# A change to a kernel

A Trainium2 kernel in raw Bass. Each change is traced through the code before it is run; then its result is given, and at the end why.

## The inputs

From the reference program:

~~~python
D_MODEL = 1024
BATCH = 1
SEQ = 512
DEPTH = 2
N_A_LAYERS = DEPTH // 2
N_B_LAYERS = DEPTH - N_A_LAYERS
CONV_WIDTH = 2 * D_MODEL
CONV_KERNEL = 31
N_HEADS = 16
QK_NOPE_DIM = 128
QK_ROPE_DIM = 64
V_HEAD_DIM = 128
KV_LORA_RANK = D_MODEL // 4
Q_LORA_RANK = D_MODEL // 2
ROPE_THETA = 10000.0
Q_BLOCK = 128
LN_EPS = 1e-5
RMS_EPS = 1e-6
MASK_VALUE = -1e30
kernel_name = "yoco_conformer_conv_mla_deepnorm"
_drawn_inputs = setup_inputs
def setup_inputs(seed: int = 0) -> dict:
    key = jax.random.key(seed)
    ks = jax.random.split(key, 20)
    f32 = jnp.float32
    beta = (8.0 * DEPTH) ** -0.25
    E = CONV_WIDTH
    HV = N_HEADS * V_HEAD_DIM
    def dense(k, shape, fan_in, scale=1.0):
        return jax.random.normal(k, shape, f32) * (scale * fan_in ** -0.5)
    def gain(k, shape):
        return 1.0 + 0.02 * jax.random.normal(k, shape, f32)
    def small(k, shape):
        return 0.02 * jax.random.normal(k, shape, f32)
    return {
        "x": jax.random.normal(ks[0], (BATCH, SEQ, D_MODEL), f32),
        "positions": jnp.broadcast_to(jnp.arange(SEQ, dtype=jnp.int32), (BATCH, SEQ)),
        "ln_g": gain(ks[1], (DEPTH, D_MODEL)),
        "ln_b": small(ks[2], (DEPTH, D_MODEL)),
        "a_w_in": dense(ks[3], (N_A_LAYERS, D_MODEL, 3 * E), D_MODEL),
        "a_b_in": small(ks[4], (N_A_LAYERS, 3 * E)),
        "a_conv_w": dense(ks[5], (N_A_LAYERS, CONV_KERNEL, E), CONV_KERNEL),
        "a_conv_b": small(ks[6], (N_A_LAYERS, E)),
        "a_norm_g": gain(ks[7], (N_A_LAYERS, E)),
        "a_norm_b": small(ks[8], (N_A_LAYERS, E)),
        "a_w_out": dense(ks[9], (N_A_LAYERS, E, D_MODEL), E, beta),
        "a_b_out": small(ks[10], (N_A_LAYERS, D_MODEL)),
        "kv_w_down": dense(ks[11], (D_MODEL, KV_LORA_RANK + QK_ROPE_DIM), D_MODEL),
        "kv_norm_g": gain(ks[12], (KV_LORA_RANK,)),
        "kv_w_uk": dense(ks[13], (KV_LORA_RANK, N_HEADS, QK_NOPE_DIM), KV_LORA_RANK),
        "kv_w_uv": dense(ks[14], (KV_LORA_RANK, N_HEADS, V_HEAD_DIM), KV_LORA_RANK),
        "b_w_in": dense(ks[15], (N_B_LAYERS, D_MODEL, Q_LORA_RANK + HV), D_MODEL),
        "b_q_norm_g": gain(ks[16], (N_B_LAYERS, Q_LORA_RANK)),
        "b_w_uq": dense(ks[17], (N_B_LAYERS, Q_LORA_RANK, N_HEADS, QK_NOPE_DIM + QK_ROPE_DIM), Q_LORA_RANK),
        "b_w_out": dense(ks[18], (N_B_LAYERS, HV, D_MODEL), HV, beta),
    }
def setup_inputs(seed=0):
    import zlib
    import numpy as np
    out = dict(_drawn_inputs(seed))
    spreads = {}
    factors = {'a_b_in': 8.0,
     'a_conv_b': 8.0,
     'a_norm_g': 8.0,
     'a_norm_b': 8.0,
     'a_b_out': 4.085,
     'kv_norm_g': 8.0,
     'b_q_norm_g': 8.0}
    for name, (base, spread) in spreads.items():
        noise = np.random.default_rng([zlib.crc32(name.encode()), seed]).standard_normal(out[name].shape)
        drawn = base * np.exp(spread * noise) if base else spread * noise
        out[name] = __import__('jax').numpy.asarray(drawn.astype(out[name].dtype))
    for name, factor in factors.items():
        out[name] = (out[name] * factor).astype(out[name].dtype)
    return out
~~~

## The kernel

This version passes the check below. Parts that the changes do not touch are left out, as marked.

~~~python
from contextlib import ExitStack
import numpy as np
import concourse.bass as bass
from concourse import mybir
F32 = mybir.dt.float32
F32R = mybir.dt.float32r
I32 = mybir.dt.int32
ALU = mybir.AluOpType
ACT = mybir.ActivationFunctionType
P = 128
BANK = 512
DEPTH = 2
D_MODEL = 1024
SEQ = 512
CONV_WIDTH = 2 * D_MODEL
TAPS = 31
PAD = TAPS - 1
N_HEADS = 16
NOPE = 128
ROPE = 64
# ... lines 21 to 28 left out
SM_SCALE = float((NOPE + ROPE) ** -0.5)
# ... lines 30 to 35 left out
PAIRS = N_HEADS // 2
# ... lines 37 to 52 left out
UK = QR + KQ * 2 * ROPE
# ... lines 54 to 69 left out
def wait(eng, semaphore, value):
    if not isinstance(value, int) or value > 0:
        eng.wait_ge(semaphore, value)
def trunk_kernel(nc, x, positions, ln_g, ln_b, a_w_in, a_b_in, a_conv_w, a_conv_b, a_norm_g,
# ... lines 74 to 85 left out
    with ExitStack() as ctx:
        def sem(name):
            return ctx.enter_context(nc.semaphore(name))
# ... lines 89 to 94 left out
        def at(name, base, offset_words, shape, dtype=F32):
            return nc.alloc_sbuf_tensor_at(name, shape, dtype, offset=base + 4 * offset_words)
# ... lines 97 to 101 left out
        TILE = SEQ
        reg_x = region(8 * TILE)
        reg_xt = region(16 * TILE)
        reg_u = region(CT * (SEQ + PAD))
# ... lines 106 to 108 left out
        reg_e = region(4 * TILE)
# ... lines 110 to 144 left out
        u = at("u", reg_u, 0, [P, CT, SEQ + PAD])
# ... lines 146 to 156 left out
        g_hi = at("g_hi", reg_u, 0, [P, CT, SEQ], F32R)
        g_lo = at("g_lo", reg_z, 0, [P, CT, SEQ], F32R)
        csum = at("csum", reg_e, 0, [P, SEQ])
        vsum = at("vsum", reg_e, TILE, [P, SEQ])
        vsum_odd = at("vsum_odd", reg_e, 2 * TILE, [P, SEQ])
        tap_product = [at(f"tap_product{i}", reg_e, (2 + i) * TILE, [P, SEQ]) for i in range(2)]
# ... lines 163 to 174 left out
        b_newton = at("b_newton", reg_xt, 15 * TILE, [P, SEQ])
        b_rstd = at("b_rstd", reg_e, 0, [P, 2, SEQ])
        cq_hi = at("cq_hi", reg_u, 0, [P, KQ, SEQ], F32R)
        cq_lo = at("cq_lo", reg_u, 4 * TILE, [P, KQ, SEQ], F32R)
        ckv_hi = at("ckv_hi", reg_u, 8 * TILE, [P, KV, SEQ], F32R)
        ckv_lo = at("ckv_lo", reg_u, 10 * TILE, [P, KV, SEQ], F32R)
        kr_hi = at("kr_hi", reg_u, 12 * TILE, [P, SEQ], F32R)
        kr_lo = at("kr_lo", reg_u, 13 * TILE, [P, SEQ], F32R)
        qr_raw = at("qr_raw", reg_u, 14 * TILE, [P, SEQ])
        qr_swap = at("qr_swap", reg_u, 15 * TILE, [P, SEQ])
        gate = at("gate", reg_z, 0, [P, N_HEADS, SEQ])
        k_hi = [at(f"k_hi{i}", reg_acc, (0 + i) * TILE, [P, SEQ], F32R) for i in range(2)]
        k_lo = [at(f"k_lo{i}", reg_acc, (2 + i) * TILE, [P, SEQ], F32R) for i in range(2)]
        q_hi = [at(f"q_hi{i}", reg_acc, (4 + i) * TILE, [P, SEQ], F32R) for i in range(2)]
# ... lines 189 to 196 stand in the diff
            return [at(f"{name}{slot}_{n}", base, offset, [P, hi - lo], F32R)
                    for n, ((base, offset), (lo, hi)) in enumerate(zip(places, BUNDLE_PARTS))]
        FIRST = 2
        bundle_hi = [bundle_tiles("bundle_hi", i, [(reg_w, i * BUNDLE), (reg_w, i * BUNDLE + UK)])
                     for i in range(2)]
        bundle_lo = [bundle_tiles("bundle_lo", i, [(reg_w, (2 + i) * BUNDLE), (reg_w, (2 + i) * BUNDLE + UK)])
                     for i in range(2)]
        bundle_hi.append(bundle_tiles("bundle_hi", FIRST, [(reg_x, 2 * (BUNDLE - UK)), (reg_x, 0)]))
        bundle_lo.append(bundle_tiles("bundle_lo", FIRST, [(reg_xt, 8 * TILE + BUNDLE), (reg_x, BUNDLE - UK)]))
        def piece(parts, lo, hi):
            n = 0 if hi <= UK else 1
            return parts[n][:, lo - BUNDLE_PARTS[n][0]:hi - BUNDLE_PARTS[n][0]]
        score_order = (3, 2, 1, 0)
# ... lines 210 to 213 left out
        fg_hi = [at(f"fg_hi{i}", reg_u, i * TILE, [P, SEQ], F32R) for i in range(4)]
        fg_lo = [at(f"fg_lo{i}", reg_u, (4 + i) * TILE, [P, SEQ], F32R) for i in range(4)]
        bank = [ctx.enter_context(nc.psum_tensor(f"bank{i}", [P, BANK], F32)) for i in range(8)]
        x_landed = [sem(f"x_landed{r}") for r in range(RT)]
        small_landed = sem("small_landed")
        w_landed = [sem(f"w_landed{i}") for i in range(RAW_SLOTS)]
        w_hi_ready, w_lo_ready, w_used = sem("w_hi_ready"), sem("w_lo_ready"), sem("w_used")
        ident_ready, consts_ready = sem("ident_ready"), sem("consts_ready")
        vec_turned, taps_turned, vec_ready = sem("vec_turned"), sem("taps_turned"), sem("vec_ready")
        taps_hi_ready, taps_lo_ready, taps_ready = sem("taps_hi_ready"), sem("taps_lo_ready"), sem("taps_ready")
        x_turned, xt_hi_ready, xt_lo_ready = sem("x_turned"), sem("xt_hi_ready"), sem("xt_lo_ready")
        table_step, angles_ready, rope_ready = sem("table_step"), sem("angles_ready"), sem("rope_ready")
        evacuated = sem("evacuated")
        u_ready, pad_ready = sem("u_ready"), sem("pad_ready")
        diag_hi_ready, diag_lo_ready = sem("diag_hi_ready"), sem("diag_lo_ready")
        cu_hi_ready, cu_lo_ready = sem("cu_hi_ready"), sem("cu_lo_ready")
        pe_conv_done, pe_conv_kept = sem("pe_conv_done"), sem("pe_conv_kept")
        product_ready, product_added = sem("product_ready"), sem("product_added")
        tap_done, csum_done, sums_cleared = sem("tap_done"), sem("csum_done"), sem("sums_cleared")
        mean_done, centered, squared, vsum_done, vsum_odd_done, var_done = (
            sem("mean_done"), sem("centered"), sem("squared"), sem("vsum_done"), sem("vsum_odd_done"),
            sem("var_done"))
        var_ready, rstd_cols_ready, rstd_diag_ready, rstd_spread, rstd_ready, stat_step = (
            sem("var_ready"), sem("rstd_cols_ready"), sem("rstd_diag_ready"), sem("rstd_spread"), sem("rstd_ready"),
            sem("stat_step"))
        scaled, silu_done, gated, g_hi_ready, g_lo_ready = (
            sem("scaled"), sem("silu_done"), sem("gated"), sem("g_hi_ready"), sem("g_lo_ready"))
        res_landed, res_scaled, res_ready = sem("res_landed"), sem("res_scaled"), sem("res_ready")
        y_done, y_step, var_row_ready, rstd_row_ready, rstd_step, row_ready = (
            sem("y_done"), sem("y_step"), sem("var_row_ready"), sem("rstd_row_ready"),
            sem("rstd_step"), sem("row_ready"))
        h_turned, ht_copied, ht_hi_ready, ht_lo_ready, ht_lo_pool = (
            sem("h_turned"), sem("ht_copied"), sem("ht_hi_ready"), sem("ht_lo_ready"), sem("ht_lo_pool"))
        b_step, b_sum_done, b_var_ready, b_std_ready, b_rstd_ready = (
            sem("b_step"), sem("b_sum_done"), sem("b_var_ready"),
            sem("b_std_ready"), sem("b_rstd_ready"))
        lat_scaled, lat_hi_ready, lat_lo_ready = sem("lat_scaled"), sem("lat_hi_ready"), sem("lat_lo_ready")
        k_swapped = sem("k_swapped")
# ... lines 252 to 259 stand in the diff
        prob_turned, pt_hi_ready, pt_lo_ready, pv_done, gate_ready = (
            sem("prob_turned"), sem("pt_hi_ready"), sem("pt_lo_ready"), sem("pv_done"), sem("gate_ready"))
        ln_rows_landed = sem("ln_rows_landed")
        stored = sem("stored")
        SMALL_DMAS = 9
        SHARED_TILE = 2
        SHARES = (1, 1, 3, 5)
        assert sum(SHARES) * (ROUNDS - 1) == TAPS - 1 and sum(SHARES) % 2 == 0
        MEAN_AT, VAR_AT = 11, 14
        PROJ_BANK = (7, 5, 6, 7, 5, 5, 6)
        SQUARE_STEPS = (2 * KV - 1, 2 * KV - 1 + 2 * KQ - 1)
        def landed_value(c):
            extra = 16 if isinstance(c, int) and c >= ROPE_CHUNK and (c - ROPE_CHUNK) % RAW_SLOTS == 0 else 0
            return 16 * (c // RAW_SLOTS + 1) + extra
# ... lines 274 to 276 left out
        def heads_loop(eng, step):
            with eng.Fori(0, ROUNDS - 1) as g:
# ... lines 279 to 284 left out
        def _(sp):
            def raw_free(c):
                wait(sp, w_hi_ready, c - RAW_SLOTS + 1)
                wait(sp, w_lo_ready, c - RAW_SLOTS + 1)
            def load_columns(c, slot, source, column, n=P):
                sp.dma_start(w_raw[slot][:].rearrange("p (k m) -> p k m", m=P),
# ... lines 291 to 296 left out
            for r in range(RT):
                sp.dma_start(x_in[:, r, :], x_rows[:, r, :]).then_inc(x_landed[r], 16)
# ... lines 299 to 301 left out
            sp.dma_start(taps_raw[:], a_conv_w[0]).then_inc(small_landed, 16)
            for row, vector, n in ((V_BIN, a_b_in, 3 * CT), (V_CONVB, a_conv_b, CT),
                                   (V_NG, a_norm_g, CT), (V_NB, a_norm_b, CT), (V_QG, b_q_norm_g, KQ)):
                sp.dma_start(vec_raw[row:row + n, :], vector.rearrange("a (n p) -> (a n) p", p=P)
                             ).then_inc(small_landed, 16)
            sp.dma_start(vec_raw[V_KVG:V_KVG + KV, :], kv_norm_g.rearrange("(n p) -> n p", p=P)
                         ).then_inc(small_landed, 16)
            sp.dma_start(freq[:], rope_freq).then_inc(small_landed, 16)
            sp.dma_start(pos_int[:], positions.broadcast_to([P, SEQ])).then_inc(small_landed, 16)
            load_value_gate(0, 1)
            with sp.Fori(1, ROUNDS) as j:
                load_value_gate(j)
            with sp.Fori(0, ROUNDS) as j:
# ... lines 315 to 317 left out
            def load_output_a(k):
                raw_free(OUT0 + k)
                sp.dma_start(w_raw[k % 2][:], w_out_a[k]).then_inc(w_landed[k % 2], 16)
            for k in range(SLOTS):
                load_output_a(k)
            sp.wait_ge(w_used, OUT0)
            sp.dma_start(res[:], x_rows).then_inc(res_landed, 16)
            sp.dma_start(ln_rows[:, 0, :], ln_g[0:1, :].broadcast_to([P, D_MODEL])).then_inc(res_landed, 16)
            sp.dma_start(ln_rows[:, 1, :], ln_b[0:1, :].broadcast_to([P, D_MODEL])).then_inc(res_landed, 16)
            sp.dma_start(ln_rows[:, 2, :], a_b_out.broadcast_to([P, D_MODEL])).then_inc(res_landed, 16)
            for k in range(SLOTS, CT):
                load_output_a(k)
            for n in range(LATENTS):
# ... lines 331 to 334 left out
                elif n == KV:
                    halves = w_raw[c % 2][:].rearrange("p (k b m) -> p b k m", b=2, m=ROPE)
                    for b in range(2):
                        sp.dma_start(halves[:, b], w_down[:, :, KV_RANK:KV_RANK + ROPE]
# ... lines 339 to 344 left out
            sp.wait_ge(evacuated, OUT0 + KV + 1)
            for b in range(4):
                sp.dma_start(k_swap[32 * b:32 * b + 32, :], lat[32 * (b ^ 1):32 * (b ^ 1) + 32, KV, :]
                             ).then_inc(k_swapped, 16)
            with sp.Fori(1, ROUNDS - 1) as j:
# ... lines 350 to 352 left out
            def load_bundle(p):
                wait(sp, bundle_hi_ready, 2 * p)
                wait(sp, bundle_lo_ready, 2 * p)
                for off, source in ((UK, w_uk), (UV, w_uv)):
                    sp.dma_start(bundle_raw[:, off:off + KV * 2 * NOPE].rearrange("p (k m) -> p k m", k=KV),
                                 source[:, :, bass.ds(p * 2 * NOPE, 2 * NOPE)]).then_inc(bundle_landed, 16)
                for e in range(2):
                    qn = bundle_raw[:, QN:BUNDLE].rearrange("p (k e m) -> p e k m", k=KQ, e=2)
                    qr = bundle_raw[:, QR:UK].rearrange("p (k e m) -> p e k m", k=KQ, e=2)
                    sp.dma_start(qn[:, e], w_uq[:, :, bass.ds(2 * p + e, 1), 0:NOPE].rearrange("p k o m -> p k (o m)")
                                 ).then_inc(bundle_landed, 16)
                    sp.dma_start(qr[:, e], w_uq[:, :, bass.ds(2 * p + e, 1), NOPE:NOPE + ROPE].rearrange("p k o m -> p k (o m)")
                                 ).then_inc(bundle_landed, 16)
            def swap_rotary(p):
                sp.wait_ge(qr_kept, p + 1)
                for b in range(4):
                    sp.dma_start(qr_swap[32 * b:32 * b + 32, :], qr_raw[32 * (b ^ 1):32 * (b ^ 1) + 32, :]
                                 ).then_inc(q_swapped, 16)
            for i in range(N_HEADS - ROUND, N_HEADS):
                if i == N_HEADS - 2:
                    sp.wait_ge(lat_scaled, LATENTS)
# ... lines 374 to 385 stand in the diff
                raw_free(c)
                sp.dma_start(w_raw[c % 2][:], w_out_b[k]).then_inc(w_landed[c % 2], 16)
                if k == 1:
                    sp.wait_ge(pv_done, N_HEADS)
                    sp.dma_start(ln_rows_b[:, 0, :], ln_g[1:2, :].broadcast_to([P, D_MODEL])
                                 ).then_inc(ln_rows_landed, 16)
                    sp.dma_start(ln_rows_b[:, 1, :], ln_b[1:2, :].broadcast_to([P, D_MODEL])
                                 ).then_inc(ln_rows_landed, 16)
            for r in range(RT):
                for half in range(HALVES):
                    cols = slice(half * BANK, (half + 1) * BANK)
                    sp.wait_ge(row_ready, HALVES * (RT + r) + half + 1)
                    sp.dma_start(out_rows[:, r, cols], res[:, r, cols]).then_inc(stored, 16)
            sp.wait_ge(stored, 16 * RT * HALVES)
        @block.gpsimd
        def _(pool):
# ... lines 402 to 413 left out
            def split_lo(c, raw, slot):
                pool.wait_ge(w_hi_ready, c + 1)
                wait(pool, w_used, c - SLOTS + 1)
                nc.gpsimd.tensor_tensor(w_lo[slot][:], w_raw[raw][:], w_hi[slot][:].bitcast(F32),
                                        ALU.subtract).then_inc(w_lo_ready, 1)
# ... lines 419 to 450 left out
            def conv_input_lo(j):
                pool.wait_ge(cu_hi_ready, j)
                nc.gpsimd.tensor_tensor(cu_lo[:], u[:, bass.ds(ROUND * j - 1, 1), :].rearrange("p o n -> p (o n)"),
                                        cu_hi[:].bitcast(F32), ALU.subtract).then_inc(cu_lo_ready, 1)
# ... lines 455 to 459 left out
            with pool.Fori(1, ROUNDS) as j:
# ... lines 461 to 493 left out
            def turned_lo(q):
                r, half = q // 2, q % 2
                cut = (slice(None), slice(4 * half, 4 * half + 4), slice(r * P, (r + 1) * P))
                pool.wait_ge(ht_hi_ready, q + 1)
                pool.wait_ge(ht_copied, q + 1)
                nc.gpsimd.tensor_tensor(ht_lo[cut], ht_copy[:, q, :].rearrange("p (k n) -> p k n", k=4),
                                        ht_hi[cut].bitcast(F32), ALU.subtract).then_inc(ht_lo_pool, 1)
            def split_bundle_lo(p, slot, part):
                lo, hi = BUNDLE_PARTS[part]
                pool.wait_ge(bundle_hi_ready, 2 * p + part + 1)
                nc.gpsimd.tensor_tensor(bundle_lo[slot][part][:], bundle_raw[:, lo:hi],
                                        bundle_hi[slot][part][:].bitcast(F32), ALU.subtract
                                        ).then_inc(bundle_lo_ready, 1)
            rstd_of_row(0, 0)
            rstd_of_row(1, 1)
            turned_lo(0)
            rstd_of_row(2, 2)
            turned_lo(1)
            turned_lo(2)
            turned_lo(3)
            split_lo(LAT0, LAT0 % 2, LAT0 % SLOTS)
            rstd_of_row(3, 3)
            for c in range(LAT0 + 1, FIN0):
                split_lo(c, c % 2, c % SLOTS)
                if c == FIN0 - 3:
                    split_bundle_lo(0, FIRST, 0)
            split_bundle_lo(0, FIRST, 1)
            def rotate(p, slot):
                pool.wait_ge(q_swapped, 64 * (p + 1))
                nc.gpsimd.tensor_tensor(qr_raw[:], qr_raw[:], cos[:], ALU.mult).then_inc(rope_step, 1)
# ... lines 524 to 532 stand in the diff
            with pool.Fori(0, PAIRS // 2 - 1) as i:
                for e in range(2):
                    rotate(2 * i + e + 1, (e + 1) % 2)
                    for part in range(2):
                        split_bundle_lo(2 * i + e + 2, e, part)
            rotate(PAIRS - 1, (PAIRS - 1) % 2)
            pool.wait_ge(proj_done, 7 * PAIRS)
            for k in range(CT):
                c = FIN0 + k
                split_lo(c, c % 2, c % SLOTS)
            for r in range(RT):
                rstd_of_row(RT + r, r)
        @block.scalar
        def _(act):
            def split_hi(c, raw, slot, landed):
                act.wait_ge(w_landed[raw], landed)
                wait(act, w_used, c - SLOTS + 1)
                nc.scalar.activation(w_hi[slot][:], w_raw[raw][:], ACT.Copy).then_inc(w_hi_ready, 1)
            def keep_value_gate(t, s):
                wait(act, u_ready, t - 1)
                act.wait_ge(w_used, 2 * t + 1)
                nc.scalar.activation(val[s % 2][:], bank[2 * s % 4][:], ACT.Identity,
                                     bias=vec[:, bass.ds(V_BIN + t, 1)]).then_inc(evacuated, 1)
# ... lines 556 to 575 left out
            def tap_times_u(k, slot):
                bias = {"bias": vec[:, V_CONVB + SHARED_TILE:V_CONVB + SHARED_TILE + 1]} if isinstance(k, int) and k == 0 else {}
                wait(act, product_added, k)
                nc.scalar.activation(tap_product[slot][:], u[:, SHARED_TILE, bass.ds(k, SEQ)],
                                     ACT.Identity if bias else ACT.Copy,
                                     scale=conv_w[:, bass.ds(k + SHARED_TILE * TAPS, 1)], **bias).then_inc(product_ready, 1)
            def conv_matrices(j, part):
                if part == 0:
                    act.wait_ge(w_used, 2 * ROUND * j - 1)
                for k in range(*((0, TAPS // 2) if part == 0 else (TAPS // 2, TAPS))):
                    nc.scalar.activation(
                        diag_lo[:, k, :], ident[:], ACT.Copy,
                        scale=conv_w_lo[:, bass.ds(j * (ROUND * TAPS) - TAPS + k, 1)].bitcast(F32)
                    ).then_inc(diag_lo_ready, 1)
            def conv_input_hi(j):
                act.wait_ge(u_ready, ROUND * j)
                nc.scalar.activation(cu_hi[:], u[:, bass.ds(ROUND * j - 1, 1), :].rearrange("p o n -> p (o n)"),
                                     ACT.Copy).then_inc(cu_hi_ready, 1)
# ... lines 594 to 598 left out
            for q in range(2 * RT):
                r, half = q // 2, q % 2
                act.wait_ge(x_turned, q + 1)
                nc.scalar.activation(xt_hi[:, 4 * half:4 * half + 4, r * P:(r + 1) * P],
                                     bank[q % 4][:].rearrange("p (k n) -> p k n", k=4), ACT.Copy
# ... lines 604 to 607 left out
            nc.scalar.activation(conv_w_hi[:], bank[4][:, 0:CT * TAPS], ACT.Copy).then_inc(taps_hi_ready, 1)
            act.wait_ge(vec_turned, 1)
            nc.scalar.activation(vec[:], bank[5][:, 0:V_ALL], ACT.Copy).then_inc(vec_ready, 1)
# ... lines 611 to 622 left out
            with act.Fori(1, ROUNDS) as j:
# ... lines 624 to 632 left out
            def square(t):
                act.wait_ge(centered, t + 1)
                wait(act, (vsum_done, vsum_odd_done)[t % 2], t // 2 - 1)
# ... lines 636 to 641 left out
            def branch_hi(k):
                act.wait_ge(gated, k + 1)
                nc.scalar.activation(g_hi[:, k, :], acc[:, k, :], ACT.Copy).then_inc(g_hi_ready, 1)
# ... lines 645 to 660 left out
            nc.scalar.activation(rstd_a[:], bank[7][:], ACT.Copy).then_inc(rstd_ready, 1)
# ... lines 662 to 670 left out
            for k in range(SLOTS, CT):
                output_split(k)
                if 5 <= k < 5 + RT:
                    r = k - 5
                    act.wait_ge(res_landed, 64)
                    nc.scalar.activation(res[:, r, :], res[:, r, :], ACT.Copy, scale=ALPHA
                                         ).then_inc(res_scaled, 1)
            act.wait_ge(g_lo_ready, CT)
            for q in range(2 * RT):
# ... lines 680 to 684 left out
                nc.scalar.activation(ht_hi[:, 4 * half:4 * half + 4, r * P:(r + 1) * P],
                                     bank[q][:].rearrange("p (k n) -> p k n", k=4), ACT.Copy
                                     ).then_inc(ht_hi_ready, 1)
                if q < RT:
                    nc.scalar.activation(ht_copy[:, q, :], bank[q][:], ACT.Copy).then_inc(ht_copied, 1)
            def keep_latent(n):
                act.wait_ge(w_used, LAT0 + n + 1)
                nc.scalar.activation(lat[:, n, :], bank[n % 4][:], ACT.Copy).then_inc(evacuated, 1)
            def keep_gate(i):
                act.wait_ge(w_used, BZ0 + i + 1)
                nc.scalar.activation(gate[:, i, :], bank[(LATENTS + i) % 4][:], ACT.Silu).then_inc(evacuated, 1)
            def latent_hi(m, out_ap, in_ap):
                act.wait_ge(lat_scaled, m + 1)
                nc.scalar.activation(out_ap, in_ap, ACT.Copy).then_inc(lat_hi_ready, 1)
            def split_bundle_hi(p, slot, part):
                lo, hi = BUNDLE_PARTS[part]
                act.wait_ge(bundle_landed, 96 * (p + 1))
                wait(act, proj_done, 7 * (p - 1))
                nc.scalar.activation(bundle_hi[slot][part][:], bundle_raw[:, lo:hi], ACT.Copy
# ... lines 704 to 714 stand in the diff
                    m = n - SLOTS
                    if m < LATENTS:
                        keep_latent(m)
                    else:
                        keep_gate(m - LATENTS)
                split_hi(c, c % 2, c % SLOTS, landed_value(c))
                if n == LATENTS + 7:
                    act.wait_ge(b_var_ready, 2)
                    nc.scalar.activation(b_std[:], b_var[:], ACT.Sqrt).then_inc(b_std_ready, 1)
                if n == LATENTS + 10:
                    for k in range(KV):
                        latent_hi(k, ckv_hi[:, k, :], lat[:, k, :])
                    latent_hi(KV, kr_hi[:], lat[:, KV, :])
# ... lines 728 to 738 left out
            def keep_values(p, slot):
                for half in range(2):
                    act.wait_ge(proj_done, 7 * p + half + 2)
                    nc.scalar.activation(v_hi[slot][:, 2 * half:2 * half + 2, :],
                                         bank[PROJ_BANK[1 + half]][:].rearrange("p (t n) -> p t n", t=2), ACT.Copy
                                         ).then_inc(proj_hi_ready, 1)
            def keep_head(p, e):
                for n, tile in ((0, k_hi), (1, q_hi)):
                    act.wait_ge(proj_done, 7 * p + 3 + 2 * e + n + 1)
                    nc.scalar.activation(tile[e][:], bank[PROJ_BANK[3 + 2 * e + n]][:], ACT.Copy
# ... lines 749 to 757 left out
            def transposed_hi(h):
                for g, (from_bank, group, _) in enumerate(turn_groups):
                    act.wait_ge(prob_turned, 3 * h + g + 1)
                    for b, first in group:
                        nc.scalar.activation(pt_hi[:, 0:b + 1, b * P:(b + 1) * P],
                                             bank[from_bank][:, first:first + (b + 1) * P].rearrange(
                                                 "p (k n) -> p k n", k=b + 1), ACT.Copy).then_inc(pt_hi_ready, 1)
# ... lines 765 to 774 left out
            def head(g, s):
                h = ROUND * g + s
                exps(h)
                if s % 2 == 1:
                    p = 2 * g + (s + 1) // 2
                    if not isinstance(p, int) or p < PAIRS:
# ... lines 781 to 783 left out
                    if not isinstance(p, int) or p < PAIRS - 1:
                        for part in range(2):
                            split_bundle_hi(p + 1, ((s + 1) // 2 + 1) % 2, part)
                else:
                    keep_head(2 * g + s // 2, 1)
                    p = 2 * g + s // 2 + 1
                    if not isinstance(p, int) or p < PAIRS:
# ... lines 791 to 794 left out
            act.wait_ge(proj_done, 7 * PAIRS)
            for k in range(CT):
# ... lines 797 to 799 left out
                wait(act, w_used, c - SLOTS + 1)
                nc.scalar.activation(fg_hi[k % 4][:], gate[:, k, :], ACT.Copy).then_inc(g_hi_ready, 1)
        @block.vector
        def _(dve):
            nc.vector.memset(csum[:], 0.0).then_inc(sums_cleared, 1)
            nc.vector.memset(vsum[:], 0.0).then_inc(sums_cleared, 1)
            for q in range(2 * RT):
                r, half = q // 2, q % 2
                dve.wait_ge(xt_hi_ready, q + 1)
                cut = (slice(None), slice(4 * half, 4 * half + 4), slice(r * P, (r + 1) * P))
                nc.vector.tensor_tensor(xt_lo[cut], bank[q % 4][:].rearrange("p (k n) -> p k n", k=4),
                                        xt_hi[cut].bitcast(F32), ALU.subtract).then_inc(xt_lo_ready, 1)
# ... lines 812 to 832 left out
            nc.vector.tensor_tensor(conv_w_lo[:], bank[4][:, 0:CT * TAPS], conv_w_hi[:].bitcast(F32),
                                    ALU.subtract).then_inc(taps_lo_ready, 1)
# ... lines 835 to 856 left out
            def add_to_csum(t, n):
                wait(dve, csum_done, n)
# ... lines 859 to 878 left out
            with dve.Fori(1, ROUNDS - 1) as j:
# ... lines 880 to 884 left out
            for t in range(CT + 2):
# ... lines 886 to 889 left out
                if t >= 2 and t % 2 == 0:
                    dve.wait_ge(squared, t - 1)
                    wait(dve, vsum_done, t // 2 - 1)
# ... lines 893 to 917 left out
            def branch_lo(t):
                dve.wait_ge(g_hi_ready, t + 1)
                nc.vector.tensor_tensor(g_lo[:, t, :], acc[:, t, :], g_hi[:, t, :].bitcast(F32), ALU.subtract
# ... lines 921 to 928 left out
            def row_norm(n, r, rows, scale, meanwhile=None):
                halves = [res[:, r, half * BANK:(half + 1) * BANK] for half in range(HALVES)]
                cols = [slice(half * BANK, (half + 1) * BANK) for half in range(HALVES)]
# ... lines 932 to 943 left out
                for half in range(HALVES):
                    nc.vector.scalar_tensor_tensor(out=halves[half], in0=halves[half], scalar=mean_var[:, r, 0:1],
                                                   in1=rows[:, 0, cols[half]], op0=ALU.subtract, op1=ALU.mult
                                                   ).then_inc(y_step, 1)
                dve.wait_ge(rstd_row_ready, n + 1)
                for half in range(HALVES):
                    dve.wait_ge(y_step, 6 * n + 5 + half)
                    nc.vector.scalar_tensor_tensor(out=halves[half], in0=halves[half], scalar=rstd_row[:, r, 1:2],
                                                   in1=rows[:, 1, cols[half]], op0=ALU.mult, op1=ALU.add
                                                   ).then_inc(row_ready, 1)
            dve.wait_ge(res_ready, RT)
            def turned_lo(r):
                for q in (2 * r, 2 * r + 1):
                    cut = (slice(None), slice(4 * (q % 2), 4 * (q % 2) + 4), slice(r * P, (r + 1) * P))
                    dve.wait_ge(ht_hi_ready, q + 1)
                    nc.vector.tensor_tensor(ht_lo[cut], bank[q][:].rearrange("p (k n) -> p k n", k=4),
                                            ht_hi[cut].bitcast(F32), ALU.subtract).then_inc(ht_lo_ready, 1)
# ... lines 961 to 998 left out
            for m in range(LATENTS):
                dve.wait_ge(lat_hi_ready, m + 1)
                hi, lo = ((ckv_hi[:, m, :], ckv_lo[:, m, :]) if m < KV else (kr_hi[:], kr_lo[:]) if m == KV
                          else (cq_hi[:, m - KV - 1, :], cq_lo[:, m - KV - 1, :]))
                nc.vector.tensor_tensor(lo, lat[:, m, :], hi.bitcast(F32), ALU.subtract).then_inc(lat_lo_ready, 1)
            def mask_scores(h):
                for i, b in enumerate(score_order):
                    n = (b + 1) * P
                    dve.wait_ge(scores_done, RT * h + i + 1)
                    nc.vector.memset(waited[:, b:b + 1], 0.0)
                    nc.vector.tensor_tensor_reduce(prob[:, prob_at[b] * P:prob_at[b] * P + n], bank[i % 2][:, 0:n],
                                                   mask[:, SEQ - n:SEQ], 1.0, MAX_START, ALU.add, ALU.max,
                                                   top[:, b:b + 1]).then_inc(masked, 1)
                    if i % 2 == 1:
                        dve.wait_ge(masked, RT * h + i + 1)
                        nc.vector.tensor_scalar(neg_top[:, b:b + 2], top[:, b:b + 2], -SM_SCALE, None, ALU.mult
                                                ).then_inc(neg_top_ready, 1)
            def normalise(h):
                for half, blocks in enumerate((score_order[:2], score_order[2:])):
                    dve.wait_ge(exp_done, RT * h + 2 * half + 2)
                    pair = slice(min(blocks), min(blocks) + 2)
                    nc.vector.reciprocal(inv_denom[:, pair], denom[:, pair]).then_inc(inv_ready, 1)
                    dve.wait_ge(inv_ready, 2 * h + half + 1)
                    for b in blocks:
                        block_ = prob[:, prob_at[b] * P:(prob_at[b] + b + 1) * P]
                        nc.vector.tensor_scalar(block_, block_, inv_denom[:, b:b + 1], None, ALU.mult
                                                ).then_inc(prob_ready, 1)
            def pair_lo(p, slot):
                for half in range(2):
                    dve.wait_ge(proj_hi_ready, 6 * p + half + 1)
                    cut = (slice(None), slice(2 * half, 2 * half + 2), slice(None))
                    nc.vector.tensor_tensor(v_lo[slot][cut], bank[PROJ_BANK[1 + half]][:].rearrange("p (t n) -> p t n", t=2),
                                            v_hi[slot][cut].bitcast(F32), ALU.subtract).then_inc(proj_lo_ready, 1)
            def head_lo(p, e):
                for n, (hi, lo) in enumerate(((k_hi, k_lo), (q_hi, q_lo))):
                    dve.wait_ge(proj_hi_ready, 6 * p + 2 + 2 * e + n + 1)
                    nc.vector.tensor_tensor(lo[e][:], bank[PROJ_BANK[3 + 2 * e + n]][:], hi[e][:].bitcast(F32),
                                            ALU.subtract).then_inc(proj_lo_ready, 1)
            def transposed_lo(h):
                n = 0
                for from_bank, group, _ in turn_groups:
                    n += len(group)
                    dve.wait_ge(pt_hi_ready, RT * h + n)
                    for b, first in group:
                        cut = (slice(None), slice(0, b + 1), slice(b * P, (b + 1) * P))
                        nc.vector.tensor_tensor(pt_lo[cut], bank[from_bank][:, first:first + (b + 1) * P].rearrange(
                            "p (k n) -> p k n", k=b + 1), pt_hi[cut].bitcast(F32), ALU.subtract
                        ).then_inc(pt_lo_ready, 1)
            def gate_head(h):
                dve.wait_ge(pv_done, h + 1)
                tile = gate[:, bass.ds(h, 1), :].rearrange("p o n -> p (o n)")
                nc.vector.tensor_tensor(tile, bank[4][:], tile, ALU.mult).then_inc(gate_ready, 1)
            dve.wait_ge(consts_ready, 4)
            dve.wait_ge(w_used, FIN0)
            pair_lo(0, 0)
            head_lo(0, 0)
            head_lo(0, 1)
            mask_scores(0)
            normalise(0)
            pair_lo(1, 1)
            transposed_lo(0)
            def head(g, s):
                h = ROUND * g + s
                mask_scores(h)
                if s % 2 == 1:
                    normalise(h)
                    p = 2 * g + (s + 1) // 2
                    if not isinstance(p, int) or p < PAIRS:
                        head_lo(p, 0)
                    gate_head(h - 1)
                else:
                    gate_head(h - 1)
                    normalise(h)
                    head_lo(2 * g + s // 2, 1)
                    p = 2 * g + s // 2 + 1
                    if not isinstance(p, int) or p < PAIRS:
                        pair_lo(p, (s // 2 + 1) % 2)
                transposed_lo(h)
            dve.wait_ge(evacuated, OUT0 + LATENTS + N_HEADS)
            heads_loop(dve, head)
            gate_head(N_HEADS - 1)
            for k in range(CT):
                dve.wait_ge(g_hi_ready, CT + k + 1)
                nc.vector.tensor_tensor(fg_lo[k % 4][:], gate[:, k, :], fg_hi[k % 4][:].bitcast(F32), ALU.subtract
                                        ).then_inc(g_lo_ready, 1)
# ... lines 1084 to 1087 left out
        def _(pe):
# ... lines 1089 to 1096 left out
            for r in range(RT):
                pe.wait_ge(x_landed[r], 16)
                for half in range(2):
                    q = 2 * r + half
                    wait(pe, xt_lo_ready, q - 3)
# ... lines 1102 to 1113 left out
            def columns(c, slot, out_bank, bank_free, hi, lo):
                pe.wait_ge(w_hi_ready, c + 1)
                pe.wait_ge(w_lo_ready, c + 1)
                wait(pe, evacuated, bank_free)
# ... lines 1118 to 1139 left out
            with pe.Fori(1, ROUNDS) as j:
# ... lines 1141 to 1158 left out
            def output_projection(c0, hi, lo, ring, banks_free, after=None):
                def tile(k, r, half):
                    c = c0 + k
                    cut = slice(r * P, (r + 1) * P)
                    cols = slice(half * BANK, (half + 1) * BANK)
                    return product(bank[2 * r + half][:],
                                   [(hi(k)[:, cut], lo(k)[:, cut], w_hi[c % SLOTS][:, cols], w_lo[c % SLOTS][:, cols])],
# ... lines 1166 to 1216 left out
            most, rest = slice(0, (RT - 1) * P), slice((RT - 1) * P, SEQ)
            def latent(n, cut):
# ... lines 1219 to 1221 left out
                parts = [(w_hi[c % SLOTS][:, k * P:(k + 1) * P], w_lo[c % SLOTS][:, k * P:(k + 1) * P],
                          ht_hi[:, k, cut], ht_lo[:, k, cut]) for k in range(KD)]
                return product(bank[n][:, cut], parts, True, True)
# ... lines 1225 to 1246 left out
            with pe.Fori(1, ROUNDS - 1) as j:
                gate_round(j)
            def project_pair(p, slot):
                bh, bl = bundle_hi[slot], bundle_lo[slot]
                pe.wait_ge(bundle_lo_ready, 2 * p + 1)
                wait(pe, proj_lo_ready, 6 * p - 3)
                cols = [(QR + k * 2 * ROPE, QR + (k + 1) * 2 * ROPE) for k in range(KQ)]
# ... lines 1254 to 1256 left out
                for half in range(2):
                    wait(pe, proj_lo_ready, 6 * p - 1 + half)
                    for t in range(2):
                        cut = slice((2 * half + t) * P, (2 * half + t + 1) * P)
                        last = product(bank[PROJ_BANK[1 + half]][:, t * 2 * V_DIM:(t + 1) * 2 * V_DIM],
                                       [(ckv_hi[:, k, cut], ckv_lo[:, k, cut], piece(bh, *cols[k]), piece(bl, *cols[k]))
                                        for k in range(KV)], True, True)
                    last.then_inc(proj_done, 1)
            def project_head(p, e, slot):
                bh, bl = bundle_hi[slot], bundle_lo[slot]
                pe.wait_ge(bundle_lo_ready, 2 * p + 2)
                if e == 0:
                    pe.wait_ge(qr_kept, p + 1)
                else:
                    pe.wait_ge(proj_lo_ready, 6 * p + 4)
                cols = [(UK + k * 2 * NOPE + e * NOPE, UK + k * 2 * NOPE + (e + 1) * NOPE) for k in range(KV)]
                product(bank[PROJ_BANK[3 + 2 * e]][:],
                        [(piece(bh, *cols[k]), piece(bl, *cols[k]), ckv_hi[:, k, :], ckv_lo[:, k, :]) for k in range(KV)],
                        True, True).then_inc(proj_done, 1)
                pe.wait_ge(proj_lo_ready, 6 * p + 1 + e)
                cols = [(QN + k * 2 * NOPE + e * NOPE, QN + k * 2 * NOPE + (e + 1) * NOPE) for k in range(KQ)]
                product(bank[PROJ_BANK[4 + 2 * e]][:],
                        [(piece(bh, *cols[k]), piece(bl, *cols[k]), cq_hi[:, k, :], cq_lo[:, k, :]) for k in range(KQ)],
# ... lines 1280 to 1287 stand in the diff
                    wait(pe, masked, RT * h + i - 1)
# ... lines 1289 to 1297 stand in the diff
                    for b, first in group:
                        for k in range(b + 1):
                            last = nc.tensor.transpose(bank[to_bank][:, first + k * P:first + (k + 1) * P],
                                                       prob[:, (prob_at[b] + k) * P:(prob_at[b] + k + 1) * P],
                                                       ident[:])
                    last.then_inc(prob_turned, 1)
            def attend(h, e, slot):
                pe.wait_ge(pt_lo_ready, RT * (h + 1))
                wait(pe, gate_ready, h)
                cols = slice(e * V_DIM, (e + 1) * V_DIM)
                for k in range(RT):
                    last = product(bank[4][:, k * P:], [(v_hi[slot][:, k, cols], v_lo[slot][:, k, cols],
                                                        pt_hi[:, k, k * P:], pt_lo[:, k, k * P:])],
                                   k == 0, k == RT - 1)
# ... lines 1312 to 1322 left out
            def head(g, s):
                h = ROUND * g + s
                scores(h, 2 * g + s // 2, s % 2, (s // 2) % 2)
                if s % 2 == 1:
                    p = 2 * g + (s + 1) // 2
                    if not isinstance(p, int) or p < PAIRS:
                        project_head(p, 0, ((s + 1) // 2) % 2)
                    attend(h - 1, (s - 1) % 2, ((s - 1) // 2) % 2)
                else:
# ... lines 1332 to 1334 left out
                    if not isinstance(p, int) or p < PAIRS:
# ... lines 1336 to 1344 left out
def kernel(**inputs):
# ... lines 1346 to 1351 left out
    pair = _np.arange(0, ROPE, 2, dtype=_np.float32) / _np.float32(ROPE)
    table = _np.ones((P, 2), _np.float32)
    table[:, 0] = _np.tile(_np.power(_np.float32(ROPE_THETA), -pair), 4)
    table[:, 1] = _np.tile(_np.repeat(_np.array([-1.0, 1.0], _np.float32), ROPE // 2), 2)
# ... lines 1356 to 1361 left out
~~~

## The check

Each version is built for the chip and then run in the instruction-level simulator with its race detector on. The run must end, and the outputs must be finite and agree with the reference within bounds. A version can fail by a data race, a semaphore race, a deadlock, NaN or inf, wrong values, a read of memory that it has not written, or a refusal by the build. The simulator fills memory that was never written with NaN and refuses most reads of bytes that still belong to an earlier tile.

## Change 1, to the kernel above

~~~diff
--- before.py
+++ after.py
@@ -189,8 +189,10 @@
         q_lo = [at(f"q_lo{i}", reg_acc, (6 + i) * TILE, [P, SEQ], F32R) for i in range(2)]
         v_hi = [at(f"v_hi{i}", reg_acc, (8 + 2 * i) * TILE, [P, RT, 2 * V_DIM], F32R) for i in range(2)]
         v_lo = [at(f"v_lo{i}", reg_acc, (12 + 2 * i) * TILE, [P, RT, 2 * V_DIM], F32R) for i in range(2)]
-        qr_hi = [at(f"qr_hi{i}", reg_e, i * TILE, [P, SEQ], F32R) for i in range(2)]
-        qr_lo = [at(f"qr_lo{i}", reg_e, (2 + i) * TILE, [P, SEQ], F32R) for i in range(2)]
+        qr_lo = at("qr_lo", reg_u, 15 * TILE, [P, SEQ], F32R)
+        qr_stack = [[at(f"qr_stack{i}_{e}", reg_e, (2 * i + e) * TILE, [P, SEQ], F32R) for e in range(2)]
+                    for i in range(2)]
+        head_rows = (slice(0, ROPE), slice(ROPE, 2 * ROPE))
         bundle_raw = at("bundle_raw", reg_xt, 8 * TILE, [P, BUNDLE])
         prob_at = [0, 1, 3, 6]
         def bundle_tiles(name, slot, places):
@@ -252,8 +254,9 @@
         bundle_landed, bundle_hi_ready, bundle_lo_ready = (
             sem("bundle_landed"), sem("bundle_hi_ready"), sem("bundle_lo_ready"))
         proj_done, proj_hi_ready, proj_lo_ready = sem("proj_done"), sem("proj_hi_ready"), sem("proj_lo_ready")
-        qr_kept, q_swapped, rope_step, qr_rotated, qr_hi_ready, qr_lo_ready = (
-            sem("qr_kept"), sem("q_swapped"), sem("rope_step"), sem("qr_rotated"), sem("qr_hi_ready"), sem("qr_lo_ready"))
+        qr_kept, q_swapped, rope_step, qr_rotated, qr_hi_ready, qr_split, qr_lo_ready = (
+            sem("qr_kept"), sem("q_swapped"), sem("rope_step"), sem("qr_rotated"), sem("qr_hi_ready"),
+            sem("qr_split"), sem("qr_lo_ready"))
         scores_done, masked, neg_top_ready, exp_done, inv_ready, prob_ready = (
             sem("scores_done"), sem("masked"), sem("neg_top_ready"), sem("exp_done"),
             sem("inv_ready"), sem("prob_ready"))
@@ -374,12 +377,21 @@
                     load_bundle(0)
                 raw_free(BZ0 + i)
                 load_columns(None, (BZ0 + i) % 2, w_in_b, Q_RANK + i * P)
+            def move_rotary_lo(p, slot):
+                sp.wait_ge(qr_split, 2 * p + 2)
+                for e in range(2):
+                    sp.dma_start(qr_stack[slot][e][head_rows[1 - e], :].bitcast(F32), qr_lo[head_rows[e], :].bitcast(F32)
+                                 ).then_inc(qr_lo_ready, 16)
             load_bundle(1)
             swap_rotary(0)
-            with sp.Fori(1, PAIRS - 1) as p:
-                load_bundle(p + 1)
-                swap_rotary(p)
+            move_rotary_lo(0, 0)
+            with sp.Fori(0, PAIRS // 2 - 1) as i:
+                for e in range(1, 3):
+                    load_bundle(2 * i + e + 1)
+                    swap_rotary(2 * i + e)
+                    move_rotary_lo(2 * i + e, e % 2)
             swap_rotary(PAIRS - 1)
+            move_rotary_lo(PAIRS - 1, (PAIRS - 1) % 2)
             sp.wait_ge(proj_done, 7 * PAIRS)
             for k in range(CT):
                 c = FIN0 + k
@@ -524,9 +536,11 @@
                 nc.gpsimd.tensor_tensor(qr_swap[:], qr_swap[:], sin[:], ALU.mult).then_inc(rope_step, 1)
                 pool.wait_ge(rope_step, 2 * p + 2)
                 nc.gpsimd.tensor_tensor(qr_raw[:], qr_raw[:], qr_swap[:], ALU.add).then_inc(qr_rotated, 1)
-                pool.wait_ge(qr_hi_ready, p + 1)
-                nc.gpsimd.tensor_tensor(qr_lo[slot][:], qr_raw[:], qr_hi[slot][:].bitcast(F32), ALU.subtract
-                                        ).then_inc(qr_lo_ready, 1)
+                for e in range(2):
+                    rows = head_rows[e]
+                    pool.wait_ge(qr_hi_ready, 2 * p + e + 1)
+                    nc.gpsimd.tensor_tensor(qr_lo[rows, :], qr_raw[rows, :], qr_stack[slot][e][rows, :].bitcast(F32),
+                                            ALU.subtract).then_inc(qr_split, 1)
             rotate(0, 0)
             for part in range(2):
                 split_bundle_lo(1, 1, part)
@@ -704,11 +718,14 @@
                                      ).then_inc(bundle_hi_ready, 1)
             def keep_rotary(p):
                 act.wait_ge(proj_done, 7 * p + 1)
-                wait(act, qr_lo_ready, p)
+                wait(act, qr_lo_ready, 32 * p)
                 nc.scalar.activation(qr_raw[:], bank[PROJ_BANK[0]][:], ACT.Copy).then_inc(qr_kept, 1)
             def rotary_hi(p, slot):
                 act.wait_ge(qr_rotated, p + 1)
-                nc.scalar.activation(qr_hi[slot][:], qr_raw[:], ACT.Copy).then_inc(qr_hi_ready, 1)
+                for e in range(2):
+                    rows = head_rows[e]
+                    nc.scalar.activation(qr_stack[slot][e][rows, :], qr_raw[rows, :], ACT.Copy
+                                         ).then_inc(qr_hi_ready, 1)
             for n in range(SLOTS, LATENTS + N_HEADS):
                 c = LAT0 + n
                 if n >= SLOTS:
@@ -1280,8 +1297,7 @@
                         True, True).then_inc(proj_done, 1)
             def scores(h, p, e, slot):
                 pe.wait_ge(proj_lo_ready, 6 * p + 4 + 2 * e)
-                pe.wait_ge(qr_lo_ready, p + 1)
-                half = slice(e * ROPE, (e + 1) * ROPE)
+                half, stack = head_rows[e], qr_stack[slot][e]
                 for i, b in enumerate(score_order):
                     n = (b + 1) * P
                     cut = slice(b * P, n)
@@ -1289,9 +1305,12 @@
                     if i == 1:
                         wait(pe, pt_lo_ready, RT * h - 2)
                     product(bank[i % 2][:, 0:n],
-                            [(q_hi[e][:, cut], q_lo[e][:, cut], k_hi[e][:, 0:n], k_lo[e][:, 0:n]),
-                             (qr_hi[slot][half, cut], qr_lo[slot][half, cut], kr_hi[half, 0:n], kr_lo[half, 0:n])],
-                            True, True).then_inc(scores_done, 1)
+                            [(q_hi[e][:, cut], q_lo[e][:, cut], k_hi[e][:, 0:n], k_lo[e][:, 0:n])], True, False)
+                    if i == 0:
+                        pe.wait_ge(qr_lo_ready, 32 * p + 32)
+                    nc.tensor.matmul(bank[i % 2][:, 0:n], stack[half, cut], kr_lo[half, 0:n], start=False, stop=False)
+                    nc.tensor.matmul(bank[i % 2][:, 0:n], stack[:, cut], kr_hi[:, 0:n], start=False, stop=True
+                                     ).then_inc(scores_done, 1)
             def turn(h):
                 for to_bank, group, normalised in turn_groups:
                     pe.wait_ge(prob_ready, RT * h + normalised)
~~~

### Trace

1. The hunks in order.
- Hunk 1: `qr_hi`/`qr_lo` pairs go; `qr_stack[i][e]` takes the four tiles of `reg_e`; a single F32R `qr_lo` sits at `reg_u` 15·TILE; `head_rows` is 0:64, 64:128.
- Hunk 2: new semaphore `qr_split`.
- Hunk 3: SP gains `move_rotary_lo`, two SBUF-to-SBUF DMAs, each +16 on `qr_lo_ready`; the loop becomes 3 trips of two pairs.
- Hunk 4: Pool's subtract splits into two 64-partition halves, incrementing `qr_split`.
- Hunk 5: `keep_rotary` waits for `qr_lo_ready` 32p; `rotary_hi` makes two half copies, +1 each on `qr_hi_ready`.
- Hunks 6 and 7: `scores` waits for 32p+32 at i == 0 and ends with two plain matmuls, K=64 and K=128, into `bank[i % 2]`.

2. Space and aliasing. `reg_e = region(4 * TILE)`; offsets (2i+e)·TILE are 0..3, the same bytes as before. `qr_lo` and `qr_swap` are both `at(..., reg_u, 15 * TILE, [P, SEQ])`: identical bytes, 2048 per partition, under two names. Step 5 orders these.

3. SP loop. PAIRS = 8, so `Fori(0, 3)`, e in 1, 2. Trip 0: bundles 2, 3, pairs 1, 2, slots 1, 0. Trip 1: bundles 4, 5, pairs 3, 4. Trip 2: bundles 6, 7, pairs 5, 6. Tail: pair 7, slot 1. Slot equals p % 2 throughout, matching Pool's `rotate(2 * i + e + 1, (e + 1) % 2)` and PE's `(s // 2) % 2`. The calls of `rotary_hi` are left out; its signature is unchanged.

4. Counts. `qr_hi_ready` gains 2 per pair; Pool waits 2p+e+1: 1, 2 for p=0; 7, 8 for p=3; 15, 16 for p=7. `qr_split` gains 2 per pair; SP waits 2, 8, 16. `qr_lo_ready` gains 32 per pair; PE waits 32, 128, 256; ACT waits 0 (skipped by `wait`), 96, 224.
Can a wait be met by the wrong increments? The Trainium skill, DMA: Bandwidth & Descriptors, warns that a later DMA's early increments can fill a shared count, and that only the full count means landed. Both waits are on the full sum of the two DMAs. Moves of p+1 need `qr_split` 2p+4, behind `q_swapped`, `qr_kept` p+2 and `wait(act, qr_lo_ready, 32 * p)` at p+1. So they issue only after ACT saw 32p+32, and that value is reached by moves 0..p alone. For `qr_split`, SP waits on both halves, and the next pair's subtracts lie behind SP's own later `swap_rotary`.

5. The shared bytes of `qr_swap` and `qr_lo`.
- Does the subtract overwrite `qr_swap` while the add reads it? The add increments `qr_rotated`; `act.wait_ge(qr_rotated, p + 1)` precedes the copies; `pool.wait_ge(qr_hi_ready, 2 * p + e + 1)` precedes the subtract. The add has completed by then.
- Does swap p+1 overwrite `qr_lo` while move p reads it? `sp.wait_ge(qr_kept, p + 1)` at p+1 needs `keep_rotary(p+1)`, which waited for 32(p+1), the completion of both moves.
- Who writes `qr_lo` under that name before the move reads it? Both halves, by the subtracts, behind `qr_split` 2p+2. `qr_swap` is rewritten under its name by four DMAs of 32 partitions before `q_swapped` 64(p+1).
- `qr_raw` is rewritten by `keep_rotary(p+1)` after the moves, hence after the subtracts that read it.

6. Writers and readers of `qr_stack[slot][e]`. ACT writes `head_rows[e]`, the DMA writes `head_rows[1 - e]`: all 128 partitions are written before `stack[:, cut]` is read. The wait at i == 0 on 32p+32 covers both, since the moves lie behind the ACT copies through `qr_split`. It stands before the first matmul that reads `stack`; the `product` ahead of it reads only q and k tiles.
Is a slot overwritten while `scores` of pair p−2 reads it? `rotary_hi(p)` follows `keep_rotary(p)`, which waits `proj_done` 7p+1, incremented in `project_pair(p)`. The even branch of PE's `head` is left out, but ACT and DVE name pair `2 * g + s // 2 + 1` at the even head 2p−2. ACT reaches that point after `exps(h - 1)` and `exps(h)`, later than heads 2p−4 and 2p−3 that read the slot. The move follows the ACT copies, so it inherits this order.

7. Deadlock. SP now blocks in move p until `qr_split` 2p+2, and `load_bundle(p + 2)` issues after it. Pool order is `rotate(p)`, then `split_bundle_lo(p + 1)`; bundle p+1 was loaded before swap p. ACT order is keep_rotary(p) at head 2p−2, `rotary_hi(p)` and `split_bundle_hi(p + 1)` around head 2p−1. None needs bundle p+2 before `qr_split` 2p+2. `load_bundle(p + 2)` waits `bundle_lo_ready` 2p+4, which Pool gives only after `rotate(p)`, so the new wait delays nothing: for p=0, bundle 2 needs 4, given by `split_bundle_lo(1, 1, part)` after `rotate(0, 0)`. PE's wait moved later by one product, and its producers need no `scores_done` of that head. No cycle forms.

8. Values. For e=0 the stack holds hi of head 0 in rows 0:64 and lo of head 0 in rows 64:128. The matmuls give hi·`kr_lo`[0:64], then hi·`kr_hi`[0:64] + lo·`kr_hi`[64:128]. This needs the rotary key in both halves. SP loads `w_down[:, :, KV_RANK:KV_RANK + ROPE]` for both `b in range(2)`, and the table is tiled 4 and 2 times, so the halves are equal. The body of `product` is left out; a lo·lo term, if it had one, is of second order. `start=False` adds onto columns 0:n that the first product just wrote.

9. Legality. ACT and Pool halves start at partitions 0 and 64 with all operands aligned; Pool touches SBUF only. The matmul `stack[half, cut]`, `kr_lo[half, 0:n]` is [64,128] by [64,n], both from the same partition, n ≤ 512. The Trainium skill, PSUM, warns about different row tiles writing one bank; here for one head it is always the same K=64 tile, and before the next head writes a bank, `wait(pe, masked, RT * h + i - 1)` covers the earlier head's matmuls into it.

10. The move's dtype. The Trainium skill, DMA: Bandwidth & Descriptors, says a float32r destination always casts, which SP cannot do. Both sides are `.bitcast(F32)`, so the DMA is a plain F32 copy, legal on SP. The consequence is that half of an F32R matmul operand is produced by an F32-typed write, while every other printed F32R operand is written by an engine with F32R output. The bytes are copies of Pool's F32R result, so the numbers are already rounded. Likewise `qr_lo` (F32R) shares bytes with DMA-written `qr_swap`, but no matmul reads it. Whether the build refuses a matmul operand with such a producer, the Trainium skill does not say; no printed line shows a refusal.

11. Weighing. Counts, aliasing, slot reuse, deadlock and values each close on a quoted line. The riskiest new access is the move writing `qr_stack[slot][e][head_rows[1 - e], :]` from bytes shared with `qr_swap`; `wait(act, qr_lo_ready, 32 * p)` and `pe.wait_ge(qr_lo_ready, 32 * p + 32)` close it. The open doubt is a build refusal over the F32 write into an F32R operand, which would come first if it exists but rests on nothing printed. The version is expected to pass.

Verdict before the run: it passes the check (chance of passing: 62 in 100).

### Result

The version failed with a data race.

~~~text
RaceCondition: Serialization hazard (Pool instruction with Q7 core 0 reading SBUF partitions 64-79 then Pool instruction with Q7 core 4 reading SBUF partitions 64-79): the earlier instruction is Pool instruction #188 and engine Pool is only synchronized with Pool instructions through #186 when the current instruction issues; two Q7 cores both reading, or both writing, the same 16 SBUF partitions at the same time can corrupt data and hang the Pool engine (seen on trn2 hardware). Make the Pool engine wait for the earlier instruction's completion before it issues the current one.
Earlier instruction:
I-1218 :  PL TensorTensor wait:S[qr_hi_ready]>=2 out=[dt.float32r@qr_lo_149_set+32768:[[512, 64], [1, 512]]] in=[dt.float32@qr_raw_134_set+32768:[[512, 64], [1, 512]], dt.float32@qr_stack0_1_151_set+32768:[[512, 64], [1, 512]]] op=AluOpType.subtract  update:S[qr_split]++1
Current instruction:
I-1220 :  PL TensorTensor wait:S[bundle_hi_ready]>=3 out=[dt.float32r@bundle_lo1_0_161_set:[[1024, 128], [1, 1024]]] in=[dt.float32@bundle_raw_154_set:[[2560, 128], [1, 1024]], dt.float32@bundle_hi1_0_157_set:[[1024, 128], [1, 1024]]] op=AluOpType.subtract  update:S[bundle_lo_ready]++1
~~~

## Trying a fix

The message names two Pool reads of partitions 64-79 by different Q7 cores. #188 is the `qr_lo` subtract for e == 1 with `qr_hi_ready` >= 2, thus p = 0; its operands start at partition 64, so core 0 takes 64-79. The current instruction is `split_bundle_lo(1, 1, 0)`, with `bundle_hi_ready` >= 3; it starts at partition 0, so core 4 takes 64-79. That wait says nothing of the subtract, and Pool is synchronized only through #186, the add. Change 1's `rows = head_rows[e]` on Pool brought the offset. The halves themselves touch disjoint partitions, and the add is complete before them. A repair must make Pool wait for `qr_split` 2p+2 before its next full-width instruction. Placed at the end of `rotate`, one wait covers the first call, the loop and the last call before `split_lo`.

~~~diff
--- before.py
+++ after.py
@@ -542,4 +542,5 @@
                     nc.gpsimd.tensor_tensor(qr_lo[rows, :], qr_raw[rows, :], qr_stack[slot][e][rows, :].bitcast(F32),
                                             ALU.subtract).then_inc(qr_split, 1)
+                pool.wait_ge(qr_split, 2 * p + 2)
             rotate(0, 0)
             for part in range(2):
~~~

`qr_split` gains two per pair, so 2p+2 needs both halves of pair p complete: 2 after pair 0, 16 after pair 7. Only Pool's two earlier subtracts feed it, so no cycle forms, and the next increments come after the wait. Every following full-width Pool instruction then finds the offset cores finished. The remaining risk is a fault that this stop hid, in the moves into `qr_stack`, the slot reuse or the split matmuls of `scores`; the trace's orders for these appear to hold. Chance of passing: 85 in 100.

The patched version passed the check.

The run confirms that `pool.wait_ge(qr_split, 2 * p + 2)` removes the race; the patched version was not run on a chip. It cures the fault and keeps the whole change, giving up the overlap of the half subtracts with the next Pool instruction. "A repair must make Pool wait for `qr_split` 2p+2" is too strong: a wait for `qr_lo_ready` 32p+32 lies behind both subtracts too. No other printed place needs mending.

## Why change 1 failed

The deciding rule comes from the message: two Q7 cores must not both read, or both write, the same 16 partitions at once, whatever the tensors. In the passing kernel the subtract covered `qr_lo[slot][:]`, all 128 partitions like its neighbour, so each group stayed with one core.

The Trainium skill, GPSIMD Engine Reference, agrees that consecutive Pool instructions are no barrier between cores. The message reports corruption and hangs seen on trn2; the chip was not run.

The trace in hindsight. Step 9 went wrong: "ACT and Pool halves start at partitions 0 and 64 with all operands aligned; Pool touches SBUF only." It took a Pool instruction starting at partition 64 as safe once its operands were legal. Step 5 ordered the subtract against what came before it and against other engines, and step 7 wrote down "Pool order is `rotate(p)`, then `split_bundle_lo(p + 1)`" only to test for deadlock. No step asked what orders the last half subtract against the next Pool instruction.

In the failing version `qr_split` was waited on by SP alone. Step 11 therefore named the wrong access as riskiest. The counts in steps 3, 4 and 7 recount correctly. The doubt of step 10 was no fault in this check: the patched version keeps the `.bitcast(F32)` move and passed.

To carry over. When a change gives a GpSimd instruction operands that start at another partition than those of its neighbours, as a cut into parts does, work out which core serves each group of 16 partitions in each instruction. Where two Pool instructions both read, or both write, one group through different cores, check that Pool executes an explicit drain between the two, or waits on the earlier one's completion semaphore, or on something ordered after it, before it issues the later one, even if the two share no tensor. This holds whichever of the two has the shifted start; where the cores agree on every shared group, this hazard asks for no wait.
